# A change to a kernel

A Trainium2 kernel in raw Bass. Each change is traced through the code before it is run; then its result is given, and at the end why.

## The inputs

From the reference program:

~~~python
D_MODEL = 1024
BATCH = 1
SEQ = 512
DEPTH = 2
N_META = 16
EPS = 1e-6
A_HEADS = 4
A_WIDTH = D_MODEL
A_HEAD_DIM = A_WIDTH // A_HEADS
A_CHUNK = 64
B_WIDTH = D_MODEL
B_BLOCKS = 8
B_BLOCK_DIM = B_WIDTH // B_BLOCKS
B_CONV = 4
LRU_C = 8.0
C_HEADS = D_MODEL // 128
C_QK_DIM = D_MODEL // (2 * C_HEADS)
C_V_DIM = 2 * C_QK_DIM
ROT_DIM = C_QK_DIM // 4
ROPE_THETA = 500000.0
Q_BLOCK = 128
D_FF = 4 * D_MODEL
N_AB = (DEPTH + 1) // 2
N_C = DEPTH // 2
AB_SPLITS = [A_WIDTH, A_WIDTH, A_WIDTH, A_WIDTH, A_HEADS, A_HEADS, B_WIDTH, B_WIDTH]
AB_IN = sum(AB_SPLITS)
C_SPLITS = [C_HEADS * 2 * C_QK_DIM, C_HEADS * 2 * C_QK_DIM, C_HEADS * C_V_DIM]
C_IN = sum(C_SPLITS)
HEAD_DIM = 64
N_EVEN = (DEPTH + 1) // 2
N_ODD = DEPTH // 2
NORM_EPS = 1e-6
D_FF_2 = ((8 * D_MODEL // 3 + 255) // 256) * 256
POOL_WINDOWS = (2, 4, 8, 16)
POOL_GROUPS = len(POOL_WINDOWS)
POOL_WIDTH = D_MODEL // 4
POOL_GC = POOL_WIDTH // POOL_GROUPS
ATTN_Q_HEADS = (3 * D_MODEL // 4) // HEAD_DIM
def setup_inputs(seed=0):
    out = dict(first_inputs(seed))
    for name, value in second_inputs(seed + 1).items():
        if name != "x":
            out[name + "_2"] = value
    return out
def setup_inputs(seed=0):
    import zlib
    import numpy as np
    out = dict(_drawn_inputs(seed))
    spreads = {}
    factors = {'lru_b_r': 64.0,
     'lru_b_i': 52.262,
     'ev_sink_2': 8.0,
     'cv_dw_b_2': 6.577,
     'cv_ln_g_2': 4.577,
     'cv_ln_b_2': 26.56,
     'ssm_conv_b_2': 3.775,
     'ssm_D_2': 10.31,
     'ssm_norm_w_2': 5.222}
    for name, (base, spread) in spreads.items():
        noise = np.random.default_rng([zlib.crc32(name.encode()), seed]).standard_normal(out[name].shape)
        drawn = base * np.exp(spread * noise) if base else spread * noise
        out[name] = jnp.asarray(drawn.astype(out[name].dtype))
    for name, factor in factors.items():
        out[name] = (out[name] * factor).astype(out[name].dtype)
    return out
~~~

## The kernel

This version passes the check below. Parts that the changes do not touch are left out, as marked.

~~~python
import math
from contextlib import ExitStack
import numpy as np
import concourse.bass as bass
from concourse import mybir
P = 128
D = 1024
DT = D // P
META = 16
SEQ = 512
# ... lines 11 to 16 stand in the diff
ROT1, THETA1 = C_QK // 4, 500000.0
LAMBDA_INIT = 0.8 - 0.6 * math.exp(-0.3)
FF1_PARTS = [8, 8, 8, 8]
# ... lines 20 to 22 left out
HD = 64
# ... lines 24 to 27 left out
SSM_HEADS, SSM_GROUPS = 16, 4
EPS = 1e-6
BIG = 1e30
CHUNKS = {}
def _plan():
    n = 0
    def take(name, count):
# ... lines 35 to 41 stand in the diff
        take(f"mlp0_up{p}", f)
        take(f"mlp0_down{p}", 8)
    for name, count in (("cq", 8), ("ck", 8), ("cv", 8), ("c_out", 8)):
        take(name, count)
    for p, f in enumerate(FF1_PARTS):
# ... lines 47 to 53 left out
    for name, count in (("eu", 2), ("ek", 2), ("ev", 2), ("eq", 6), ("e_out", 8)):
# ... lines 55 to 57 left out
    for name, count in (("ga", 4), ("gb", 4), ("dt", 1), ("xbc", 16), ("z", 8), ("o_out_g", 8), ("o_out_y", 8)):
# ... lines 59 to 63 left out
VEC = {}
def _vecs():
    n = 0
    for name, cols in (("norm_mix", 16), ("norm_mlp", 16), ("norm_final", 8), ("mlstm_norm", 8), ("conv_w", 32),
                       ("conv_b", 8), ("b_r", 8), ("b_i", 8), ("lam", 8), ("subln", 1), ("norm_w_2", 96),
                       ("pool_scale", 2), ("dw_w", 4 * CONV_K), ("dw_b", 4), ("ln_g", 4), ("ln_b", 4),
                       ("sconv_w", 64), ("sconv_b", 16), ("ssm_d", 8), ("ssm_norm", 8), ("i_bias", 1),
                       ("f_bias", 1), ("a_log", 32), ("dt_bias", 32), ("sink", 12), ("c_lambda", 256)):
        VEC[name] = n
# ... lines 73 to 84 left out
def build(nc, xT, weights, vecs, mats, lru_w, pool_w, rope1, rope2, pool_inv, out):
    f32, f32r = mybir.dt.float32, mybir.dt.float32r
    ALU, ACT, AX = mybir.AluOpType, mybir.ActivationFunctionType, mybir.AxisListType
    tt, stt, ts = nc.vector.tensor_tensor, nc.vector.scalar_tensor_tensor, nc.vector.tensor_scalar
    mm = nc.tensor.matmul
    ctx = ExitStack()
    with ctx:
# ... lines 92 to 99 left out
        YH, YL = sb("y_hi", [P, DT, T1], f32r), sb("y_lo", [P, DT, T1], f32r)
# ... lines 101 to 104 left out
        ident = sb("ident", [P, P])
        MATS = sb("mats", [P, 8, P])
        mask_ge, mask_le, rot1, rot2 = (MATS[:, i, :] for i in range(4))
        dup = [MATS[:, 4 + i, :] for i in range(2)]
        rot_dup = [MATS[:, 6 + i, :] for i in range(2)]
        ones = sb("ones", [P, P])
        V = sb("vecs_sb", [P, VEC["end"]])
        PW = sb("pool_w_sb", [P, 2, P])
        ROPE = sb("rope_sb", [P, 2, T1])
        SM = sb("small", [P, 64])
        ident_b, mask_b = sb("ident_bf16", [P, P], mybir.dt.bfloat16), sb("mask_bf16", [P, P], mybir.dt.bfloat16)
        C_SUM = sb("c_sums", [P, 34])
        COL = sb("columns", [P, 144])
        RS, ACC = sb("scale", [P, T1]), sb("square_sum", [P, T1])
        ar_at = nc.sbuf_base
        AR = sb("arena", [P, 35 * T1])
# ... lines 121 to 125 left out
        mask_gb = sb("mask_ge_bf16", [P, P], mybir.dt.bfloat16)
        def area(at, tiles, width=T1):
            return AR[:, at * T1:at * T1 + tiles * width].rearrange("p (f t) -> p f t", t=width)
        G = ctx.enter_context(nc.psum_tensor("psum", [P, 8, 512], f32))
        GF = G[:, :, :].rearrange("p b n -> p (b n)")
# ... lines 131 to 136 left out
        def vec(name, i=0, rows=P):
            return V[0:rows, VEC[name] + i:VEC[name] + i + 1]
# ... lines 139 to 143 left out
        tile_done, psum_free = sem("tile_done"), sem("psum_free")
# ... lines 145 to 152 left out
        h_ready, h_high, h_low = sem("h_ready"), sem("h_high"), sem("h_low")
        silu_done = sem("silu_done")
        ones_ready = sem("ones_ready")
# ... lines 156 to 163 stand in the diff
            "e_pt", "e_ptc", "e_ptd", "e_pv", "e_o", "e_ot", "inv_loaded",
            "o_dt", "o_ab", "o_tr", "o_ft", "o_cv", "o_si", "o_xt", "o_xc", "o_cb", "o_cc", "o_xs", "o_of", "o_oe", "o_bc",
            "o_gp", "o_w", "o_m", "o_y", "o_yd", "o_z", "o_g", "o_gc", "o_mu", "o_xm", "o_sl")}
# ... lines 167 to 171 left out
        def acc(n, c):
            s = (n + c) % slots(n)
            return G[:, 2 * s:2 * s + 2, 0:T1 // 2] if is1(n) else G[:, s:s + 1, 0:T2]
        def toks(ap, n):
            return ap.rearrange("p (a t) -> p a t", a=2 if is1(n) else 1)
        def width(n):
            return T1 if is1(n) else T2
        def fours(eng, count, step, peel=False, start=0):
            full = count // 4
# ... lines 181 to 199 left out
        def pieces(c0, c1):
            return [(a, b) for a, b in ((c0, min(c1, 512)), (max(c0, 512), c1)) if a < b]
# ... lines 202 to 278 left out
        def product(pe, n, count, hi, lo, kt=8, start=0, follow=False, parts=None):
# ... lines 280 to 304 left out
        def act_idle(act, n, count, start=0):
            def step(i, c):
                if n + c + 2 + 4 * (i if isinstance(i, int) else 0) < N_CHUNKS:
                    split_high(act, n + 2, i, c)
            fours(act, count, step, peel=(n + count + 2 > N_CHUNKS), start=start)
# ... lines 310 to 318 left out
        def take_scaled(dve, n, count, dst, offset=0):
            w = width(n)
            take(dve, n, count, lambda ps, i, c: tt(toks(dst[:, 4 * i + c, offset:offset + w], n), ps,
                                                    toks(RS[:, 0:w], n), ALU.mult))
# ... lines 323 to 412 left out
        def root_dve(dve, name, w, scale=1.0):
# ... lines 414 to 850 left out
        def ffn_act(act, i):
            first_act(act, f"f{i}", CHUNKS[f"ffn{i}_up0"])
            for p, f in enumerate(FF2_PARTS):
                n = CHUNKS[f"ffn{i}_up{p}"]
                def work(j, c):
                    act.wait_ge(psum_free, 4 * j + n + c + 1 + 4)
# ... lines 857 to 859 left out
                    else:
                        nc.scalar.activation(YH[:, 2 * j + c // 2, 0:T2], SCR[:, c // 2, 0:T2],
                                             ACT.Copy).then_inc(h_high, 1)
# ... lines 863 to 872 left out
        def ffn_dve(dve, i):
            first_dve(dve, f"f{i}", CHUNKS[f"ffn{i}_up0"])
            for p, f in enumerate(FF2_PARTS):
                n, (s, _) = CHUNKS[f"ffn{i}_up{p}"], SPLIT_AT[f"ffn{i}_{p}"]
                u = i * sum(FF2_PARTS) + sum(FF2_PARTS[:p])
                def step(j, c):
                    if c % 2:
                        dve.wait_ge(silu_done, 2 * j + u + c // 2 + 1)
                    dve.wait_ge(tile_done, 4 * j + n + c + 1)
                    if c % 2 == 0:
                        tt(SCR[:, 2 + c // 2, 0:T2], acc(n, c)[:, 0, :], RS[:, 0:T2], ALU.mult).then_inc(psum_free, 1)
                        return
                    tt(SCR[:, c // 2, 0:T2], acc(n, c)[:, 0, :], SCR[:, 2 + c // 2, 0:T2],
                       ALU.mult).then_inc(psum_free, 1)
                    dve.drain()
                    dve.wait_ge(h_high, 2 * j + s + c // 2 + 1)
                    tt(YL[:, 2 * j + c // 2, 0:T2], SCR[:, c // 2, 0:T2], YH[:, 2 * j + c // 2, 0:T2],
                       ALU.subtract).then_inc(h_low, 1)
                fours(dve, 2 * f, step)
                if p == 0:
                    take_scaled(dve, CHUNKS[f"ffn{i}_down{p}"], 8, YF)
                elif p < len(FF2_PARTS) - 1:
                    take_scaled_add(dve, CHUNKS[f"ffn{i}_down{p}"], 8, YF, T2)
            def finish(ps, f, c):
                tt(ps, ps, RS[:, c], ALU.mult)
                dve.drain()
                return tt(YF[:, f, c], YF[:, f, c], ps, ALU.add)
# ... lines 900 to 910 stand in the diff
            dve.drain()
            ts(out, w, 1.0 / 15, None, ALU.mult)
            dve.drain()
# ... lines 914 to 919 stand in the diff
            dve.drain()
        XB = AR[:, 0:DT * (T1 + 3)].rearrange("p (f t) -> p f t", t=T1 + 3)
        XC, GATE = area(9, 2), area(11, 8)
        LRU_W = AR[:, 19 * T1:19 * T1 + 16 * P].rearrange("p (f m) -> p f m", m=P)
        RG, IG, AE, TH, UU, VV = (area(23 + i, 1)[:, 0, :] for i in range(6))
        DECAY = SM[:, 0:8]
        MQ, MK = area(11, 8), area(0, 8)
        def lru_act(act):
            nc.scalar.activation(SM[:, 8:16], V[:, VEC["lam"]:VEC["lam"] + 8], ACT.Abs)
            act.drain()
            nc.scalar.activation(SM[:, 16:24], SM[:, 8:16], ACT.Exp, scale=-1.0).then_inc(st["lru_sp"], 1)
            act_idle(act, CHUNKS["xb"], 8, start=1)
            def step(i, c):
                split_high(act, CHUNKS["gate"] + 2, i, c)
                act.wait_ge(psum_free, 4 * i + CHUNKS["gate"] + c + 1 + 4)
# ... lines 935 to 938 left out
            for f in range(DT):
# ... lines 940 to 943 left out
                nc.scalar.activation(IG, GF[:, 3072:3072 + T1], ACT.Sigmoid,
                                     bias=vec("b_i", f)).then_inc(st["lru_sg"], 1)
                act.drain()
                nc.scalar.activation(AE, RG, ACT.Exp, scale=DECAY[:, f:f + 1])
                nc.scalar.activation(TH, RG, ACT.Tanh, scale=DECAY[:, f:f + 1]).then_inc(st["lru_ex"], 1)
                nc.scalar.activation(SM[:, 62:63], ones[:, 0:1], ACT.Sqrt)
                act.wait_ge(st["lru_v"], f + 1)
                nc.scalar.activation(VV, UU, ACT.Sqrt, scale=-1.0).then_inc(st["lru_sq"], 1)
                split_high(act, CHUNKS["qk"] + 2, f // 2, 2 * (f % 2))
                act.wait_ge(h_ready, READY_AT["lru"] + f + 1)
                nc.scalar.activation(XH[:, f, :], SCR[:, 2 + f % 2, :], ACT.Copy).then_inc(h_high, 1)
# ... lines 955 to 972 left out
        def lru_dve(dve):
# ... lines 974 to 982 left out
            ts(DECAY, SM[:, 8:16], -LRU_C, None, ALU.mult).then_inc(st["lru_sp"], 1)
# ... lines 984 to 992 left out
            def projected(f, c):
                n = CHUNKS["qk"] + 2 * f + c
                dve.wait_ge(tile_done, n + 1)
                tt(toks((MQ, MK)[c][:, f, :], n), acc(n, 0), toks(RS[:, :], n), ALU.mult).then_inc(psum_free, 1)
            for f in range(DT):
# ... lines 998 to 1004 left out
                stt(UU, UU, 1.0, TH, ALU.add, ALU.mult).then_inc(st["lru_v"], 1)
# ... lines 1006 to 1018 left out
                tt(XL[:, f, :], SCR[:, 2 + f % 2, :], XH[:, f, :], ALU.subtract).then_inc(h_low, 1)
                projected(f, 1)
        def tail(j):
            return min(P, T1 - P * j)
        N_TT = (T1 + P - 1) // P
# ... lines 1024 to 1135 stand in the diff
                nc.scalar.activation(MK[:, 4 * i + c, :], MK[:, 4 * i + c, :], ACT.Sigmoid).then_inc(st["ml_og"], 1)
            fours(act, 8, step)
            act.wait_ge(st["ml_gate"], 1)
            heads_act(act, "mh", MQ, A_HEADS, 2, 0, 0, YH, T1,
# ... lines 1140 to 1190 stand in the diff
            for f in range(DT):
                last = tt(MQ[:, f, :], MQ[:, f, :], MK[:, f, :], ALU.mult)
            last.then_inc(st["ml_gate"], 1)
            heads_dve(dve, "mh", MQ, A_HEADS, 2, A_DIM, gains("mlstm_norm", 0), 0, 0, YH, YL, T1,
# ... lines 1195 to 1203 left out
        NEGM = [SM[:, 44 + 2 * i:46 + 2 * i] for i in range(2)]
        SUM0, SUM1 = C_SUM[:, 0:32], [C_SUM[:, 32 + i:33 + i] for i in range(2)]
        QT = T2 // P
        C_UNITS = [(h, i) for h in range(C_HEADS) for i in range(QT)]
        T_BANK, O_BANK = 6, 7
        C_SS, C_DEV, C_ROOT = (COL[:, 32 * i:32 * i + 32] for i in range(3))
# ... lines 1210 to 1217 left out
        def score_parts(n, c):
# ... lines 1219 to 1223 left out
            bank = 2 * (uses[c] % 3)
# ... lines 1225 to 1229 left out
        def rot_pe(pe, f):
            src = (QA, KA)[f // DT]
            pe.wait_ge(psum_free, CHUNKS["cq"] + f + 1 + 4)
# ... lines 1233 to 1259 left out
        def diff_pe(pe):
# ... lines 1261 to 1275 left out
            def scores(n):
                h, i = C_UNITS[n]
                t0 = META + P * i
                held = score_pairs(n)[-1] - 3
                if held >= 0:
                    pe.wait_ge(st["c_e"], unit_of_pair(held) + 1)
                for a in range(len(score_parts(n, 0))):
                    for c in range(2):
                        bank, k0, k1 = score_parts(n, c)[a]
                        rows = slice(C_QK * c, C_QK * c + C_QK)
                        mm(G[:, bank, 0:k1 - k0], QA[rows, h, t0:t0 + P], KA[rows, h, k0:k1], start=True, stop=k1 <= t0)
                for c in range(2):
                    bank, k0, _ = score_parts(n, c)[-1]
                    last = mm(G[:, bank, t0 - k0:t0 - k0 + P], ident_b[:, :], mask_b[:, :], start=False, stop=True)
                last.then_inc(st["c_s"], 1)
            def values(n):
                h, i = C_UNITS[n]
                pe.wait_ge(st["c_ptc"], transposed(n))
                if i == 0 and h:
                    pe.wait_ge(st["c_o"], h)
                out = G[:, O_BANK, P * i:P * i + P]
                mm(out, PT_META[:, P * i:P * i + P], VT_META[0:META, P * h:P * h + P], start=True, stop=False)
                for b in range(i + 1):
                    last = mm(out, PT[:, b, P * i:P * i + P], VT[:, b, P * h:P * h + P], start=False, stop=(b == i))
                if i == QT - 1:
                    last.then_inc(st["c_pv"], 1)
# ... lines 1302 to 1333 left out
        def diff_act(act):
# ... lines 1335 to 1381 left out
            def scaled(h):
                for i in range(2):
                    last = nc.scalar.activation(QA[:, h, P * i:P * i + P], QA[:, h, P * i:P * i + P], ACT.Copy,
                                                scale=C_ROOT[:, QT * h + i:QT * h + i + 1])
                last.then_inc(st["c_onl"], 1)
# ... lines 1387 to 1393 left out
        def diff_dve(dve):
# ... lines 1395 to 1416 left out
            def maxima(n):
                dve.wait_ge(st["c_s"], n + 1)
                h, i = C_UNITS[n]
                if i < 3:
                    bank = score_parts(n, 0)[0][0]
# ... lines 1422 to 1452 left out
            stt(C_DEV, C_SS, 1.0 / C_V, SUM0, ALU.mult, ALU.add).then_inc(st["c_dev"], 1)
# ... lines 1454 to 1457 left out
            def scaled(h):
                o = QA[:, h, 2 * P:4 * P].rearrange("p (j m) -> p j m", m=P)
                r = C_ROOT[:, QT * h + 2:QT * h + 4].rearrange("p (j m) -> p j m", m=1)
                tt(o, o, r.broadcast_to([P, 2, P]), ALU.mult).then_inc(st["c_onh"], 1)
            scaled(0)
            for h in range(C_HEADS):
# ... lines 1464 to 1466 left out
                stt(YL[:, h, 0:T2], G[:, h % 4, :], GAIN_C, YH[:, h, 0:T2], ALU.mult, ALU.subtract).then_inc(h_low, 1)
# ... lines 1468 to 1482 left out
        E_RAW = [AR[:, 33 * T1 + 2 * i:33 * T1 + 2 * i + 2] for i in range(2)]
        E_NEG, E_SUM, E_SINK, E_REC = (AR[:, 33 * T1 + 16 + 48 * i:33 * T1 + 64 + 48 * i] for i in range(4))
        NSINK = AR[:, 33 * T1 + 208:33 * T1 + 208 + Q_HEADS]
        NB = T2 // P
        E_PAIRS = Q_HEADS // 2
        E_UNITS = [(p, n) for p in range(E_PAIRS) for n in range(NB)]
        E_RING = (CHUNKS["eq"] + 2) // 2 % 2
        def band(n):
            return max(0, n - 1), min(NB - 1, n + 1)
        def band_width(n):
            return P * (band(n)[1] - band(n)[0] + 1)
        def copied(eng, u):
            if u >= 0:
                eng.wait_ge(st["e_ptd" if E_UNITS[u][1] in (1, 2) else "e_ptc"], 2 * (u // 4) + (1, 1, 2, 2)[u % 4])
        def score_bank(u):
            return 2 * ((u + E_RING) % 2)
        def even_pe(pe):
            first_halves(pe, "even", CHUNKS["eu"])
            def keys(f):
                pe.wait_ge(psum_free, CHUNKS["ek"] + f + 1 + 4)
# ... lines 1503 to 1507 left out
            def values_rows(f):
                pe.wait_ge(psum_free, CHUNKS["ev"] + f + 1 + 4)
# ... lines 1510 to 1512 left out
            def rotated(f):
                pe.wait_ge(psum_free, CHUNKS["eq"] + f + 1 + 4)
# ... lines 1515 to 1519 left out
            def scores(u):
                p, n = E_UNITS[u]
                b0, b1 = band(n)
                w = band_width(n)
                if u >= 2:
                    pe.wait_ge(st["e_e"], u - 1)
                else:
                    pe.wait_ge(psum_free, CHUNKS["eq"] + 4 + 2 * u + 4)
                if n == 0:
                    pe.wait_ge(st["e_rope"], p + 1)
                for c in range(2):
                    rows = slice(HD * c, HD * c + HD)
                    mm(G[:, score_bank(u) + c, 0:w], EQ[rows, p, P * n:P * n + P],
                       KD[rows, (2 * p + c) // GROUP, P * b0:P * b1 + P], start=True, stop=False)
# ... lines 1534 to 1551 left out
            def values(u):
                p, n = E_UNITS[u]
                b0, b1 = band(n)
                copied(pe, u)
                if n == 0:
                    if p >= 2:
                        pe.wait_ge(h_low, SPLIT_AT["e_attn"][0] + p - 1)
                    else:
                        pe.wait_ge(h_ready, READY_AT["e_pool"] + 1 + p)
                for c in range(2):
                    kv = (2 * p + c) // GROUP
                    for b in range(b0, b1 + 1):
                        last = mm(G[:, 6 + p % 2, P * n + HD * c:P * n + HD * c + HD],
                                  EPT[u % 2][:, c, P * (b - b0):P * (b - b0) + P], EVT[:, b, HD * kv:HD * kv + HD],
                                  start=(b == b0), stop=(b == b1))
                if n == NB - 1:
                    last.then_inc(st["e_pv"], 1)
# ... lines 1569 to 1605 left out
        def even_act(act):
# ... lines 1607 to 1620 left out
            def exponents(u):
# ... lines 1622 to 1626 left out
                for c in range(2):
                    at = 2 * u + c
                    last = nc.scalar.activation(EP[u % 2][:, c, 0:w], G[:, score_bank(u) + c, 0:w], ACT.Exp,
                                                bias=E_NEG[:, at:at + 1], scale=HD ** -0.5, accum_out=E_SUM[:, at:at + 1])
# ... lines 1631 to 1663 left out
            def turned(n, cos, sin):
                dve.wait_ge(tile_done, n + 1)
                tt(cos, acc(n, 0)[:, 0, :], E_COS, ALU.mult)
                tt(sin, acc(n, 0)[:, 0, :], E_SIN, ALU.mult).then_inc(psum_free, 1)
# ... lines 1668 to 1758 left out
        NDH = 2 * SSM_HEADS
        DTC, DTE, DTZ, DTW = (columns(128 * i, 4, NDH) for i in range(4))
        LDT, SE, COLB = (columns(512 + 128 * i, 4, NDH) for i in range(3))
        CS, OF, RK = columns(896, 3, 4, SSM_HEADS), columns(1088, 3, 2, SSM_HEADS), columns(1184, 3, NDH)
# ... lines 1763 to 1782 left out
        HG = SSM_HEADS // SSM_GROUPS
# ... lines 1784 to 1832 left out
            def scores(g):
                pe.wait_ge(st["o_si"], 16 + 1)
                for j in range(NB):
                    use = 7 * g + j
                    if use == 0:
                        pe.wait_ge(st["o_dt"], 5)
                        pe.wait_ge(st["o_xc"], DT)
                    if j >= 2:
                        pe.wait_ge(st["o_cc"], NB * g + j - 1)
                    elif g:
                        pe.wait_ge(st["o_oe"], 3 * g - 1 + j)
                    mm(G[:, ring(use), :], XBC[:, 8 + g, P * j:P * j + P], XBC[:, 12 + g, 0:T2], start=True,
                       stop=True).then_inc(st["o_cb"], 1)
# ... lines 1846 to 1859 left out
            def decays(h):
                if h == 0:
                    pe.wait_ge(psum_free, CHUNKS["z"] + 8 + 4)
                if h >= 2:
                    pe.wait_ge(st["o_w"], h - 1)
                for a, m in enumerate((mask_gb, mask_b)):
                    bank = 2 * (h % 2) + a
                    mm(G[:, bank, :], SELB[0:96, SSM_HEADS * a + h:SSM_HEADS * a + h + 1].broadcast_to([96, P]), SRB[0:96, :],
                       start=True, stop=False)
                    last = mm(G[:, bank, :].rearrange("p (j m) -> p j m", m=P), ident_b[:, :],
                              m[:, :].rearrange("p (j m) -> p j m", j=1).broadcast_to([P, NB, P]), start=False, stop=True)
                last.then_inc(st["o_bc"], 1)
# ... lines 1872 to 1977 left out
            def decays(h):
                act.wait_ge(st["o_bc"], h + 1)
                if h >= 2:
                    act.wait_ge(st["o_m"], h - 1)
                w = W[h % 2]
                for a in range(2):
                    for j in range(NB):
                        last = nc.scalar.activation(w[:, a, j, :], G[:, 2 * (h % 2) + a, P * j:P * j + P], ACT.Exp,
                                                    bias=COLB[:, j, SSM_HEADS * a + h:SSM_HEADS * a + h + 1])
                last.then_inc(st["o_w"], 1)
# ... lines 1988 to 2297 left out
def _chunks(w, k0, kt, columns):
    m = len(columns) * P if isinstance(columns, list) else columns.stop - columns.start
    if isinstance(columns, list):
        cols = np.concatenate([np.arange(c, c + P) for c in columns])
        part = w[k0:k0 + kt * P][:, cols]
    else:
        part = w[k0:k0 + kt * P, columns]
    nt = (m + P - 1) // P
    full = np.zeros((DT * P, nt * P), w.dtype)
    full[0:kt * P, 0:m] = part
    return full.reshape(DT, P, nt, P).transpose(2, 1, 0, 3).reshape(nt, P, DT * P)
def pack_weights(x):
    out = np.zeros((N_CHUNKS, P, DT * P), np.float32)
    def put(name, *args):
# ... lines 2312 to 2322 stand in the diff
        at = 0
        for p, f in enumerate(FF1_PARTS):
            put(f"mlp{l}_up{p}", x["mlp_w1"][l], 0, 8, slice(at * P, (at + f) * P))
            put(f"mlp{l}_down{p}", x["mlp_w2"][l], at * P, f, slice(0, D))
# ... lines 2327 to 2350 left out
def pack_vectors(x):
    v = np.zeros((P, VEC["end"]), np.float32)
    def put(name, a):
        a = np.asarray(a).reshape(-1, P).T
        v[:, VEC[name]:VEC[name] + a.shape[1]] = a
    for name, key in (("norm_mix", "norm_mix"), ("norm_mlp", "norm_mlp"), ("norm_final", "norm_final"),
                      ("mlstm_norm", "mlstm_norm"), ("conv_w", "lru_conv_w"), ("conv_b", "lru_conv_b"),
                      ("b_r", "lru_b_r"), ("b_i", "lru_b_i"), ("lam", "lru_lambda"), ("subln", "c_subln"),
                      ("norm_w_2", "norm_w_2"), ("pool_scale", "ev_pool_scale_2"), ("dw_w", "cv_dw_w_2"),
                      ("dw_b", "cv_dw_b_2"), ("ln_g", "cv_ln_g_2"), ("ln_b", "cv_ln_b_2"),
                      ("sconv_w", "ssm_conv_w_2"), ("sconv_b", "ssm_conv_b_2"), ("ssm_norm", "ssm_norm_w_2")):
# ... lines 2362 to 2368 stand in the diff
    v[:, VEC["c_lambda"]:VEC["c_lambda"] + 256] = x["c_lambda"][0].reshape(-1)
    return v
def constants():
    m = np.zeros((9, P, P), np.float32)
    r, c = np.arange(P)[:, None], np.arange(P)[None, :]
    m[0] = np.eye(P)
# ... lines 2375 to 2390 left out
    def tables(t, rot, theta, inv=None):
# ... lines 2392 to 2400 left out
        for base in (0, 64):
            for part in range(2):
                rows = slice(base + part * half, base + (part + 1) * half)
# ... lines 2404 to 2408 left out
    for g, w in enumerate(POOL_W):
        count = np.clip(t + w - w // 2, 0, T2) - np.clip(t - w // 2, 0, T2)
# ... lines 2411 to 2423 left out
def kernel(**inputs):
# ... lines 2425 to 2428 left out
    args = [nc.dram_tensor(k, a.shape, mybir.dt.from_np(a.dtype), kind="ExternalInput").ap() for k, a in data.items()]
# ... lines 2430 to 2433 left out
~~~

## The check

Each version is built for the chip and then run in the instruction-level simulator with its race detector on. The run must end, and the outputs must be finite and agree with the reference within bounds. A version can fail by a data race, a semaphore race, a deadlock, NaN or inf, wrong values, a read of memory that it has not written, or a refusal by the build. The simulator fills memory that was never written with NaN and refuses most reads of bytes that still belong to an earlier tile. The race detector takes semaphore waits and drains, with what follows from them, as order. Queue order serves between TensorE's matmuls and transposes, except in the row-tile case below; on another engine it does not order a compute instruction's write after an earlier compute instruction's read, whatever the distance. It also counts as data races, when nothing orders them, two engines on one PSUM bank and 32-partition quadrant, reads included; two matmuls from different row tiles of one tiling mode into one bank and quadrant; and two Pool instructions in which different Q7 cores both read or both write the same 16 partitions, the cores being counted from each operand's start partition. A wait on an engine's compute instruction covers its earlier compute instructions. Most reads of SBUF or PSUM bytes last written under another tensor's name are refused, padding included.

## Change 1, to the kernel above

~~~diff
--- before.py
+++ after.py
@@ -11,6 +11,7 @@
 T1 = META + SEQ
 T2 = SEQ
 A_HEADS, A_DIM = 4, 256
+F_ROW = 32
 CONV1 = 4
 LRU_C = 8.0
 C_HEADS, C_QK, C_V = 8, 64, 128
@@ -35,7 +36,7 @@
         nonlocal n
         CHUNKS[name] = n
         n += count
-    for name, count in (("xb", 8), ("gate", 8), ("qk", 16), ("gi", 1), ("gf", 1), ("v", 8),
+    for name, count in (("xb", 8), ("gate", 8), ("qk", 16), ("gif", 1), ("v", 8),
                         ("o", 8), ("out_lru", 8), ("out_mlstm", 8)):
         take(name, count)
     for p, f in enumerate(FF1_PARTS):
@@ -156,8 +157,8 @@
         out_done = sem("out_done")
         st = {k: sem(k) for k in (
             "lru_w", "lru_sp", "lru_xc", "lru_ps", "lru_sg", "lru_ex", "lru_v", "lru_sq", "lru_h", "lru_ge",
-            "ml_gate", "ml_abs", "ml_m", "ml_em", "ml_tr", "ml_col", "ml_vt", "ml_vc", "ml_bc", "ml_bcc",
-            "ml_s", "ml_dg", "ml_d", "ml_p", "ml_pv", "ml_h", "ml_sig", "ml_rc", "ml_og",
+            "ml_gate", "ml_abs", "ml_m", "ml_em", "ml_tr", "ml_col", "ml_vt", "ml_vc", "ml_bc", "ml_bk",
+            "ml_s", "ml_o", "ml_d", "ml_p", "ml_pv", "ml_h", "ml_gx", "ml_rc", "ml_og",
             "c_lam", "c_lex", "c_mask", "c_rot", "c_rope", "c_vt", "c_vc", "c_s", "c_mx", "c_e", "c_pd", "c_pt",
             "c_ptc", "c_pv", "c_o", "c_ss", "c_dev", "c_sq", "c_root", "c_onl", "c_onh", "c_ot",
             "e_pool", "e_pm", "e_dup", "e_kd", "e_rot", "e_rope", "e_vt", "e_vc", "e_mask", "e_s", "e_mx", "e_e", "e_sk",
@@ -900,11 +901,13 @@
             dve.drain()
             close_dve(dve, f"f{i}p", finish, YF, gains("norm_w_2", FFN_NORM[i] + 1), 0.5)
         FFN_NORM = [0, 4, 6, 10]
-        def log1p(dve, out, e, z, w):
+        def log1p(dve, out, e, z, w, between=None):
             ts(z, e, 2.0, None, ALU.add)
             dve.drain()
             nc.vector.reciprocal(w, z)
             dve.drain()
+            if between:
+                between(0)
             tt(z, e, w, ALU.mult)
             dve.drain()
             tt(w, z, z, ALU.mult)
@@ -914,6 +917,8 @@
             for k in (13, 11, 9, 7, 5, 3):
                 stt(out, out, 1.0 / k, w, ALU.add, ALU.mult)
                 dve.drain()
+                if between and k == 9:
+                    between(1)
             stt(out, out, 1.0, z, ALU.add, ALU.mult)
             dve.drain()
             ts(out, out, 2.0, None, ALU.mult)
@@ -1024,112 +1029,162 @@
         QA, KA, VF = area(0, 8), area(8, 8), area(26, 8)
         VT = AR[:, 16 * T1:16 * T1 + 4 * D].rearrange("p (j m) -> p j m", m=D)
         VT_META = AR[:, 24 * T1:24 * T1 + D]
-        def vt_pe(pe, done, copied, n_end, v):
-            pe.wait_ge(psum_free, n_end + 4)
-            for f in range(DT):
+        VW = A_DIM + 1
+        MVT = AR[:, 19 * T1:19 * T1 + 4 * A_HEADS * VW].rearrange("p (j h m) -> p j h m", h=A_HEADS, m=VW)
+        MVT_REST = AR[:, 8 * T1:8 * T1 + A_HEADS * VW].rearrange("p (h m) -> p h m", m=VW)
+        MV = [area(27 + i, 1)[:, 0, :] for i in range(2)]
+        GI, RE, RBS, RL, EMR = (area(i, 1)[0:A_HEADS, 0, :] for i in (29, 31, 34, 10, 33))
+        GX, FE, FZ, FW, FL, FB = (area(i, 1)[F_ROW:F_ROW + A_HEADS, 0, :] for i in (30, 31, 32, 33, 10, 34))
+        NMR = ACC[0:A_HEADS, :]
+        ACOL = SM[:, 0:8 * N_TT]
+        DM, PM = ([area(a + i, 1)[:, 0, 0:512] for i in range(2)] for a in (29, 31))
+        HO = [AR[:, 33 * T1 + 264 * i:33 * T1 + 264 * i + A_DIM] for i in range(2)]
+        FLOOR = [SM[:, 48 + i:49 + i] for i in range(2)]
+        ML_UNITS = [(h, i) for h in range(A_HEADS) for i in (3, 4, 2, 0, 1)]
+        N_UNITS = len(ML_UNITS)
+        def decay_col(h, j, r=P):
+            return ACOL[0:r, 8 * j + h:8 * j + h + 1]
+        def v_rows(h, j):
+            return MVT[:, j, h, :] if j < 4 else MVT_REST[0:META, h, :]
+        def mlstm_pe(pe):
+            product(pe, CHUNKS["gif"], 1, YH, YL, follow=True)
+            def turned(f):
+                pe.wait_ge(psum_free, CHUNKS["v"] + f + 1 + 4)
                 if f >= 2:
-                    pe.wait_ge(copied, f - 1)
+                    pe.wait_ge(st["ml_vc"], f - 1)
                 bank = 2048 + 1024 * (f % 2)
                 last = None
                 for j in range(N_TT):
                     last = nc.tensor.transpose(GF[0:tail(j), bank + P * j:bank + P * j + P],
-                                               v[:, f, P * j:P * j + tail(j)], ident[:, :])
-                last.then_inc(done, 1)
-        def vt_act(act, done, copied, vt, rest):
+                                               MV[f % 2][:, P * j:P * j + tail(j)], ident[:, :])
+                last.then_inc(st["ml_vt"], 1)
             for f in range(DT):
-                bank = 2048 + 1024 * (f % 2)
-                act.wait_ge(done, f + 1)
-                nc.scalar.activation(vt[:, 0:4, P * f:P * f + P],
-                                     GF[:, bank:bank + 512].rearrange("p (j m) -> p j m", m=P), ACT.Copy)
-                nc.scalar.activation(rest[0:META, P * f:P * f + P], GF[0:META, bank + 512:bank + 640],
-                                     ACT.Copy).then_inc(copied, 1)
-        MV = area(27, 8)
-        MVT = AR[:, 19 * T1:19 * T1 + 4 * D].rearrange("p (j m) -> p j m", m=D)
-        MVT_REST = AR[:, 8 * T1:8 * T1 + D]
-        GI, GX, RE, RZ, RW, RL, RB = (area(i, 1)[0:A_HEADS, 0, :] for i in (19, 20, 21, 22, 23, 10, 24))
-        NMR, EMR = ACC[0:A_HEADS, :], area(33, 1)[0:A_HEADS, 0, :]
-        NMB, EMB, DM, PM0, RC, PM1, RC2 = (area(i, 1)[:, 0, :] for i in (10, 27, 28, 29, 30, 31, 32))
-        ACOL = SM[:, 0:20]
-        def mlstm_pe(pe):
-            for s, count in (("gi", 1), ("gf", 1), ("v", 8)):
-                product(pe, CHUNKS[s], count, YH, YL, follow=True)
+                product(pe, CHUNKS["v"] + f, 1, YH, YL, follow=True)
+                if f == 1:
+                    pe.wait_ge(st["lru_sg"], DT)
+                if 0 < f < DT - 1:
+                    turned(f - 1)
             pe.wait_ge(st["ml_m"], 1)
-            pe.wait_ge(st["lru_sg"], DT)
+            pe.wait_ge(st["ml_em"], 1)
+            pe.wait_ge(st["ml_vc"], DT - 2)
             last = None
             for j in range(N_TT):
-                last = nc.tensor.transpose(GF[0:tail(j), 2048 + 4 * j:2048 + 4 * j + 4],
-                                           GI[:, P * j:P * j + tail(j)], ident[0:A_HEADS, 0:A_HEADS])
+                for c, row in enumerate((GI, EMR)):
+                    last = nc.tensor.transpose(G[0:tail(j), 7, 64 + 8 * j + 4 * c:64 + 8 * j + 4 * c + 4],
+                                               row[:, P * j:P * j + tail(j)], ident[0:A_HEADS, 0:A_HEADS])
             last.then_inc(st["ml_tr"], 1)
+            turned(DT - 2)
             pe.wait_ge(st["ml_col"], 1)
-            vt_pe(pe, st["ml_vt"], st["ml_vc"], CHUNKS["v"] + 8, MV)
-            pe.wait_ge(st["ml_em"], 1)
+            turned(DT - 1)
+            def spread_rows(n):
+                h, i = ML_UNITS[n]
+                w = tail(i)
+                if n >= 2:
+                    pe.wait_ge(st["ml_d"], n - 1)
+                mm(G[:, 2 + n % 2, 0:2 * w].rearrange("p (a t) -> p a t", a=2),
+                   ident[0:A_HEADS, h:h + 1].broadcast_to([A_HEADS, P]),
+                   NMR[:, P * i:P * i + w].rearrange("p (a t) -> p a t", a=1).broadcast_to([A_HEADS, 2, w]),
+                   start=True, stop=False)
+                mm(G[:, 2 + n % 2, w:2 * w], ident_b[:, :], mask_gb[:, 0:w], start=False,
+                   stop=True).then_inc(st["ml_bc"], 1)
+            def scores(n):
+                h, i = ML_UNITS[n]
+                w = tail(i)
+                if n >= 2:
+                    pe.wait_ge(st["ml_p"], n - 1)
+                for j in range(i + 1):
+                    r = tail(j)
+                    for e in range(2):
+                        last = mm(G[0:r, n % 2, w * j:w * j + w], MK[:, 2 * h + e, P * j:P * j + r],
+                                  MQ[:, 2 * h + e, P * i:P * i + w], start=(e == 0), stop=(e == 1))
+                last.then_inc(st["ml_s"], 1)
+            def values(n):
+                h, i = ML_UNITS[n]
+                w = tail(i)
+                pe.wait_ge(st["ml_p"], n + 1)
+                if n >= 2:
+                    pe.wait_ge(st["ml_o"], n - 1)
+                for j in range(i + 1):
+                    last = mm(G[0:w, 4 + n % 2, 0:VW], PM[n % 2][0:tail(j), w * j:w * j + w], v_rows(h, j),
+                              start=(j == 0), stop=(j == i))
+                last.then_inc(st["ml_pv"], 1)
+            def back(n):
+                w = tail(ML_UNITS[n][1])
+                pe.wait_ge(st["ml_o"], n + 1)
+                if n >= 2:
+                    pe.wait_ge(st["ml_h"], n - 1)
+                for e in range(2):
+                    last = nc.tensor.transpose(G[:, 6 + n % 2, P * e:P * e + w], HO[n % 2][0:w, P * e:P * e + P],
+                                               ident[0:w, 0:w])
+                last.then_inc(st["ml_bk"], 1)
+            pe.wait_ge(psum_free, CHUNKS["v"] + 8 + 4)
+            spread_rows(0)
+            spread_rows(1)
+            scores(0)
             pe.wait_ge(st["ml_vc"], DT)
-            for h in range(A_HEADS):
-                if h:
-                    pe.wait_ge(st["ml_sig"], h)
-                last = None
-                for row, bank in ((NMR, 0), (EMR, 1024)):
-                    for a, b in pieces(0, T1):
-                        last = mm(GF[:, bank + a:bank + b], ident[0:A_HEADS, h:h + 1].broadcast_to([A_HEADS, P]),
-                                  row[:, a:b], start=True, stop=True)
-                last.then_inc(st["ml_bc"], 1)
-                for j in range(N_TT):
-                    s, r = N_TT * h + j, tail(j)
-                    if j == 0:
-                        pe.wait_ge(st["ml_bcc"], h + 1)
-                    else:
-                        pe.wait_ge(st["ml_p"], s)
-                    for a, b in pieces(P * j, T1):
-                        for e in range(2):
-                            last = mm(GF[0:r, a:b], MK[:, 2 * h + e, P * j:P * j + r], MQ[:, 2 * h + e, a:b],
-                                      start=(e == 0), stop=(e == 1))
-                    last.then_inc(st["ml_s"], 1)
-                    pe.wait_ge(st["ml_p"], s + 1)
-                    p = (PM0, PM1)[s % 2]
-                    if h and j == 0:
-                        pe.wait_ge(st["ml_h"], h)
-                    for a, b in pieces(P * j, T1):
-                        end = (3 if b <= 512 else 4)
-                        for e in range(2):
-                            v = MVT[:, j, :] if j < 4 else MVT_REST
-                            mm(GF[:, 2048 + 1024 * e + a:2048 + 1024 * e + b],
-                               v[0:r, (2 * h + e) * P:(2 * h + e + 1) * P], p[0:r, a:b],
-                               start=(j == 0), stop=(j == end))
-                        last = mm(GF[:, 1024 + a:1024 + b], ones[0:r, :], p[0:r, a:b],
-                                  start=(j == 0), stop=(j == end))
-                last.then_inc(st["ml_pv"], 1)
-            pe.wait_ge(st["ml_h"], A_HEADS)
-            product(pe, CHUNKS["o"], 8, YH, YL)
+            for n in range(N_UNITS):
+                if n + 2 < N_UNITS:
+                    spread_rows(n + 2)
+                if n + 1 < N_UNITS:
+                    scores(n + 1)
+                values(n)
+                if n:
+                    back(n - 1)
+            product(pe, CHUNKS["o"], 1, YH, YL, follow=True)
+            back(N_UNITS - 1)
+            for f in range(1, 4):
+                product(pe, CHUNKS["o"] + f, 1, YH, YL, follow=True)
+            product(pe, CHUNKS["o"] + 4, 4, YH, YL, follow=True)
             heads_pe(pe, A_HEADS, 2, 0, 0, T1,
                      lambda k: product(pe, CHUNKS["out_lru"] + 2 * k, 2, XH, XL, follow=k > 0))
             product(pe, CHUNKS["out_mlstm"], 8, YH, YL, parts=SPLIT_AT["mh"][0])
         def mlstm_act(act):
-            act_idle(act, CHUNKS["gi"], 1)
-            act_idle(act, CHUNKS["gf"], 1)
-            act.wait_ge(psum_free, CHUNKS["gf"] + 1 + 4)
-            nc.scalar.activation(RE, GX, ACT.Abs)
+            act_idle(act, CHUNKS["gif"], 1)
+            act.wait_ge(st["ml_gx"], 1)
+            nc.scalar.activation(FE, GX, ACT.Abs)
             act.drain()
-            nc.scalar.activation(RE, RE, ACT.Exp, scale=-1.0).then_inc(st["ml_abs"], 1)
-            act_idle(act, CHUNKS["v"], 8)
-            vt_act(act, st["ml_vt"], st["ml_vc"], MVT, MVT_REST)
+            nc.scalar.activation(FE, FE, ACT.Exp, scale=-1.0).then_inc(st["ml_abs"], 1)
+            def turned(f):
+                bank = 2048 + 1024 * (f % 2)
+                cols = slice(P * (f % 2), P * (f % 2) + P)
+                act.wait_ge(st["ml_vt"], f + 1)
+                nc.scalar.activation(MVT[:, :, f // 2, cols],
+                                     GF[:, bank:bank + 512].rearrange("p (j m) -> p j m", m=P), ACT.Copy)
+                nc.scalar.activation(MVT_REST[0:META, f // 2, cols], GF[0:META, bank + 512:bank + 640],
+                                     ACT.Copy).then_inc(st["ml_vc"], 1)
+            for f in range(DT):
+                act_idle(act, CHUNKS["v"] + f, 1)
+                if 0 < f < DT - 1:
+                    turned(f - 1)
             act.wait_ge(st["ml_m"], 1)
             nc.scalar.activation(EMR, RL, ACT.Exp).then_inc(st["ml_em"], 1)
-            for h in range(A_HEADS):
-                act.wait_ge(st["ml_bc"], h + 1)
-                nc.scalar.activation(NMB, GF[:, 0:T1], ACT.Copy)
-                if h:
-                    act.wait_ge(st["ml_rc"], h)
-                nc.scalar.activation(EMB, GF[:, 1024:1024 + T1], ACT.Copy).then_inc(st["ml_bcc"], 1)
-                act.drain()
-                for j in range(N_TT):
-                    s, r, c0 = N_TT * h + j, tail(j), P * j
-                    a = ACOL[0:r, 4 * j + h:4 * j + h + 1]
-                    act.wait_ge(st["ml_dg"], s + 1)
-                    if c0 + r < T1:
-                        nc.scalar.activation(DM[0:r, c0 + r:T1], NMB[0:r, c0 + r:T1], ACT.Exp, bias=a)
-                    nc.scalar.activation(DM[0:r, c0:c0 + r], DM[0:r, c0:c0 + r], ACT.Exp).then_inc(st["ml_d"], 1)
-                act.wait_ge(st["ml_pv"], h + 1)
-                nc.scalar.activation(RC, GF[:, 1024:1024 + T1], ACT.Abs).then_inc(st["ml_sig"], 1)
+            turned(DT - 2)
+            turned(DT - 1)
+            def decays(n):
+                h, i = ML_UNITS[n]
+                w = tail(i)
+                act.wait_ge(st["ml_bc"], n + 1)
+                if n >= 2:
+                    act.wait_ge(st["ml_p"], n - 1)
+                for j in range(i):
+                    nc.scalar.activation(DM[n % 2][:, w * j:w * j + w], G[:, 2 + n % 2, 0:w], ACT.Exp,
+                                         bias=decay_col(h, j))
+                nc.scalar.activation(DM[n % 2][0:w, w * i:w * i + w], G[0:w, 2 + n % 2, w:2 * w], ACT.Exp,
+                                     bias=decay_col(h, i, w)).then_inc(st["ml_d"], 1)
+            def scaled(n):
+                w = tail(ML_UNITS[n][1])
+                act.wait_ge(st["ml_rc"], n + 1)
+                if n >= 2:
+                    act.wait_ge(st["ml_bk"], n - 1)
+                nc.scalar.activation(HO[n % 2][0:w, :], G[0:w, 4 + n % 2, 0:A_DIM], ACT.Copy,
+                                     scale=FLOOR[n % 2][0:w, :]).then_inc(st["ml_o"], 1)
+            act.wait_ge(st["ml_col"], 1)
+            decays(0)
+            decays(1)
+            for n in range(N_UNITS):
+                if n + 2 < N_UNITS:
+                    decays(n + 2)
+                scaled(n)
             def step(i, c):
                 split_high(act, CHUNKS["o"] + 2, i, c)
                 act.wait_ge(psum_free, 4 * i + CHUNKS["o"] + c + 1 + 4)
@@ -1140,51 +1195,90 @@
                       lambda k: act_idle(act, CHUNKS["out_lru"] + 2 * k - 2, 2))
             tail_act(act, CHUNKS["out_mlstm"], "mlp0", [H[:, f, :] for f in range(DT)], T1, True)
         def mlstm_dve(dve):
-            for s, row, bias in (("gi", GI, "i_bias"), ("gf", GX, "f_bias")):
-                dve.wait_ge(tile_done, CHUNKS[s] + 1)
-                tt(toks(row, 0), acc(CHUNKS[s], 0)[0:A_HEADS, :, :], toks(RS[0:A_HEADS, :], 0), ALU.mult)
-                dve.drain()
-                ts(row, row, vec(bias, 0, A_HEADS), None, ALU.add).then_inc(psum_free, 1)
+            n, rows = CHUNKS["gif"], slice(F_ROW, F_ROW + A_HEADS)
+            dve.drain()
+            dve.wait_ge(tile_done, n + 1)
+            tt(toks(GX, 0), acc(n, 0)[rows, :, :], toks(RS[rows, :], 0), ALU.mult)
+            tt(toks(GI, 0), acc(n, 0)[0:A_HEADS, :, :], toks(RS[0:A_HEADS, :], 0), ALU.mult).then_inc(psum_free, 1)
+            dve.drain()
+            ts(GX, GX, V[rows, VEC["f_bias"]:VEC["f_bias"] + 1], None, ALU.add).then_inc(st["ml_gx"], 1)
+            ts(GI, GI, vec("i_bias", 0, A_HEADS), None, ALU.add)
+            nc.vector.memset(MVT[:, :, :, A_DIM:VW], 1.0)
+            nc.vector.memset(MVT_REST[0:META, :, A_DIM:VW], 1.0)
+            nc.vector.tensor_copy(ident_b[:, :], ident[:, :])
+            nc.vector.tensor_copy(mask_gb[:, :], mask_ge)
+            def value(f):
+                c = CHUNKS["v"] + f
+                if f >= 2:
+                    dve.wait_ge(st["ml_vt"], f - 1)
+                dve.wait_ge(tile_done, c + 1)
+                tt(toks(MV[f % 2], 0), acc(c, 0), toks(RS[:, :], 0), ALU.mult).then_inc(psum_free, 1)
             dve.wait_ge(st["ml_abs"], 1)
             dve.drain()
-            log1p(dve, RL, RE, RZ, RW)
-            take_scaled(dve, CHUNKS["v"], 2, MV)
-            stt(RL, GX, 0.0, RL, ALU.min, ALU.subtract)
-            dve.drain()
-            nc.vector.tensor_tensor_scan(RB, ones[0:A_HEADS, 0:1].broadcast_to([A_HEADS, T1]), RL, 0.0,
-                                         ALU.mult, ALU.add)
-            dve.drain()
-            tt(GI, GI, RB, ALU.subtract)
+            log1p(dve, FL, FE, FZ, FW, value)
+            stt(FL, GX, 0.0, FL, ALU.min, ALU.subtract)
+            dve.drain()
+            nc.vector.tensor_tensor_scan(FB, ones[rows, 0:1].broadcast_to([A_HEADS, T1]), FL, 0.0, ALU.mult, ALU.add)
+            dve.drain()
+            nc.vector.tensor_copy(RBS, FB)
+            dve.drain()
+            value(2)
+            tt(GI, GI, RBS, ALU.subtract)
             dve.drain()
             nc.vector.tensor_tensor_scan(RE, GI, GI, 0.0, ALU.max, ALU.max)
             dve.drain()
-            tt(RL, RB, RE, ALU.add)
+            tt(RL, RBS, RE, ALU.add)
             ts(NMR, RE, -1.0, None, ALU.mult)
             dve.drain()
             ts(RL, RL, -1.0, 88.0, ALU.mult, ALU.min).then_inc(st["ml_m"], 1)
-            take_scaled(dve, CHUNKS["v"] + 2, 6, MV[:, 2:8, :])
+            for f in range(3, DT):
+                value(f)
             dve.wait_ge(st["ml_tr"], 1)
-            nc.vector.tensor_copy(ACOL[:, 0:16], GF[:, 2048:2064])
-            nc.vector.tensor_copy(ACOL[0:META, 16:20], GF[0:META, 2064:2068]).then_inc(st["ml_col"], 1)
-            for h in range(A_HEADS):
-                dve.wait_ge(st["ml_bcc"], h + 1)
-                for j in range(N_TT):
-                    s, r, c0 = N_TT * h + j, tail(j), P * j
-                    dve.drain()
-                    stt(DM[0:r, c0:c0 + r], NMB[0:r, c0:c0 + r], ACOL[0:r, 4 * j + h:4 * j + h + 1],
-                        mask_ge[0:r, 0:r], ALU.add, ALU.add).then_inc(st["ml_dg"], 1)
-                    dve.wait_ge(st["ml_d"], s + 1)
-                    dve.wait_ge(st["ml_s"], s + 1)
-                    stt((PM0, PM1)[s % 2][0:r, c0:T1], GF[0:r, c0:T1], A_DIM ** -0.5, DM[0:r, c0:T1],
-                        ALU.mult, ALU.mult).then_inc(st["ml_p"], 1)
-                dve.wait_ge(st["ml_sig"], h + 1)
-                tt(RC, RC, EMB, ALU.max).then_inc(st["ml_rc"], 1)
-                dve.drain()
-                nc.vector.reciprocal(RC2, RC)
-                dve.drain()
-                for e in range(2):
-                    last = tt(MQ[:, 2 * h + e, :], GF[:, 2048 + 1024 * e:2048 + 1024 * e + T1], RC2, ALU.mult)
-                last.then_inc(st["ml_h"], 1)
+            w = 8 * (N_TT - 1)
+            nc.vector.tensor_copy(ACOL[:, 0:w], G[:, 7, 64:64 + w])
+            nc.vector.tensor_copy(ACOL[0:META, w:w + 8], G[0:META, 7, 64 + w:72 + w]).then_inc(st["ml_col"], 1)
+            def weighted(n):
+                h, i = ML_UNITS[n]
+                w, full = tail(i), min(i + 1, 4)
+                dve.wait_ge(st["ml_d"], n + 1)
+                dve.wait_ge(st["ml_s"], n + 1)
+                if n >= 2:
+                    dve.wait_ge(st["ml_pv"], n - 1)
+                last = stt(PM[n % 2][:, 0:w * full], G[:, n % 2, 0:w * full], A_DIM ** -0.5, DM[n % 2][:, 0:w * full],
+                           ALU.mult, ALU.mult)
+                if i == 4:
+                    last = stt(PM[n % 2][0:w, 4 * w:5 * w], G[0:w, n % 2, 4 * w:5 * w], A_DIM ** -0.5,
+                               DM[n % 2][0:w, 4 * w:5 * w], ALU.mult, ALU.mult)
+                last.then_inc(st["ml_p"], 1)
+            def shares(n):
+                h, i = ML_UNITS[n]
+                w = tail(i)
+                dve.wait_ge(st["ml_pv"], n + 1)
+                if n >= 2:
+                    dve.wait_ge(st["ml_o"], n - 1)
+                total = G[0:w, 4 + n % 2, A_DIM:VW]
+                ts(FLOOR[n % 2][0:w, :], total, -1.0, None, ALU.mult)
+                dve.drain()
+                stt(FLOOR[n % 2][0:w, :], total, ACOL[0:w, 8 * i + 4 + h:8 * i + 5 + h], FLOOR[n % 2][0:w, :],
+                    ALU.max, ALU.max)
+                dve.drain()
+                nc.vector.reciprocal(FLOOR[n % 2][0:w, :], FLOOR[n % 2][0:w, :]).then_inc(st["ml_rc"], 1)
+            def taken(n):
+                h, i = ML_UNITS[n]
+                w = tail(i)
+                dve.wait_ge(st["ml_bk"], n + 1)
+                nc.vector.tensor_copy(MQ[:, 2 * h:2 * h + 2, P * i:P * i + w],
+                                      G[:, 6 + n % 2, 0:2 * P].rearrange("p (e t) -> p e t", e=2)[:, :, 0:w]
+                                      ).then_inc(st["ml_h"], 1)
+            dve.drain()
+            weighted(0)
+            for n in range(N_UNITS):
+                if n + 1 < N_UNITS:
+                    weighted(n + 1)
+                shares(n)
+                if n:
+                    taken(n - 1)
+            taken(N_UNITS - 1)
             take_scaled(dve, CHUNKS["o"], 8, MK)
             dve.drain()
             dve.wait_ge(st["ml_og"], DT)
@@ -2312,11 +2406,13 @@
         c = _chunks(*args)
         out[CHUNKS[name]:CHUNKS[name] + len(c)] = c
     w = x["ab_w_in"][0]
-    out[CHUNKS["qk"]:CHUNKS["gi"]:2] = _chunks(w, 0, 8, slice(0, 1024))
-    out[CHUNKS["qk"] + 1:CHUNKS["gi"]:2] = _chunks(w, 0, 8, slice(1024, 2048))
-    for name, a, b in (("v", 2048, 3072), ("o", 3072, 4096), ("gi", 4096, 4100),
-                       ("gf", 4100, 4104), ("xb", 4104, 5128), ("gate", 5128, 6152)):
+    out[CHUNKS["qk"]:CHUNKS["gif"]:2] = _chunks(w, 0, 8, slice(0, 1024))
+    out[CHUNKS["qk"] + 1:CHUNKS["gif"]:2] = _chunks(w, 0, 8, slice(1024, 2048))
+    for name, a, b in (("v", 2048, 3072), ("o", 3072, 4096), ("xb", 4104, 5128), ("gate", 5128, 6152)):
         put(name, w, 0, 8, slice(a, b))
+    gates = np.zeros((D, P), np.float32)
+    gates[:, 0:A_HEADS], gates[:, F_ROW:F_ROW + A_HEADS] = w[:, 4096:4100], w[:, 4100:4104]
+    put("gif", gates, 0, 8, slice(0, P))
     put("out_mlstm", x["ab_w_out"][0], 0, 8, slice(0, D))
     put("out_lru", x["ab_w_out"][0], D, 8, slice(0, D))
     for l in range(2):
@@ -2362,7 +2458,7 @@
         put(name, x[key])
     put("ssm_d", np.repeat(x["ssm_D_2"][0], HD))
     v[0:A_HEADS, VEC["i_bias"]] = x["ab_if_bias"][0, 0:A_HEADS]
-    v[0:A_HEADS, VEC["f_bias"]] = x["ab_if_bias"][0, A_HEADS:]
+    v[F_ROW:F_ROW + A_HEADS, VEC["f_bias"]] = x["ab_if_bias"][0, A_HEADS:]
     v[:, VEC["a_log"]:VEC["a_log"] + 32] = x["ssm_A_log_2"][0].reshape(-1)
     v[:, VEC["dt_bias"]:VEC["dt_bias"] + 32] = x["ssm_dt_bias_2"][0].reshape(-1)
     v[:, VEC["sink"]:VEC["sink"] + Q_HEADS] = x["ev_sink_2"][0]
~~~

### Trace

1. The diff, hunk by hunk.
- `F_ROW = 32`: new start partition for the forget gate.
- `_plan`: `("gi", 1), ("gf", 1)` becomes `("gif", 1)`, so every chunk number from `v` on falls by one.
- `st`: drops `ml_bcc`, `ml_dg`, `ml_sig`; adds `ml_bk`, `ml_o`, `ml_gx`.
- `log1p`: a `between` callback, called twice.
- mLSTM areas: `MVT` (257 columns a head), `MVT_REST`, two `MV` tiles, gate rows at partitions 0 and 32, `DM`, `PM`, `HO`, `FLOOR`, `ACOL`.
- `mlstm_pe`, `mlstm_act`, `mlstm_dve`: 20 units (head, query tile). Scores use banks 0-1, decays 2-3, values 4-5, transposes back 6-7.
- `pack_weights` and `pack_vectors`: forget gate columns and forget bias move to 32..35.

2. Space in the arena, with T1 = 528. `MVT` starts at 10032 and has 4*4*257 = 4112 elements, ending at 14144, below 27*528 = 14256 where `MV[0]` starts. `MVT_REST` is 4224..5252, below area 10 at 5280. `HO` ends at 17424+264+256 = 17944, below area 34 at 17952. `ACOL` is `SM[:, 0:40]` and `FLOOR` is columns 48-49. No overlap among live pieces.

3. Are the gate rows legal? `tt(toks(GX, 0), acc(n, 0)[rows...], toks(RS[rows...], 0)` has PSUM and SBUF inputs, both at 32. The F-row operations all start at 32; `tensor_copy(RBS, FB)` carries the result to 0 with one input. Weights and bias land at the same rows. Closed.

4. Do V transposes and products deadlock? At f=1 PE issues product v+1, then `turned(0)`, which needs `value(0)`, called inside `log1p` after `ml_abs`. `value(2)` waits `ml_vt` 1, from `turned(0)`. At f=3 `turned(2)` waits `ml_vc` 1, given by ACT's `turned(0)` at its f=1. `value(7)` waits `ml_vt` 6, from `turned(5)` at f=6. ACT then takes `ml_m`, raised before `value(3)`. The last two turns follow in the same order on both engines. Closed by these counts.

5. Bank 7 receives the gate columns at 64..104. PE waits `ml_vc` at DT-2 = 6, so ACT has read turn 5 from banks 6-7. Turn 6 goes to banks 4-5, and turn 7 waits `ml_col`. Closed.

6. Units 0, 1, 10, 19. `spread_rows(n)` waits `ml_d` n-1, so ACT has read that bank for n-2; `scores(n)` waits `ml_p` n-1; `values(n)` waits `ml_p` n+1 and `ml_o` n-1; `back(n)` waits `ml_o` n+1 and `ml_h` n-1. For unit 10 these are 9, 9, 11/9 and 11/9. ACT's `decays(2)` needs `ml_bc` 3 and `ml_p` 1; `spread_rows(2)` needs `ml_d` 1, already raised by `decays(0)`. No cycle. At n=19 `values(19)` waits `ml_p` 20, which covers DVE's score read and, through `ml_d`, ACT's decay read, before product `o` writes low banks.

7. Unwritten bytes or write-after-read? For i=4, w=16: `DM` columns 0..64 are full, and the fifth block is written and read at rows 0:16 only. The ones column is memset before `ml_p`. `FLOOR` reuse waits `ml_o`. `PM` reuse waits `ml_pv`. `taken(n)` overwrites only the query columns that `scores(n)` read, after `ml_bk`. `HO` reuse waits `ml_bk`. ACT's read of `GX` is drained before `DM[1]` overwrites it. Closed.

8. Is the accumulation sound? The Trainium skill's PSUM page says `first_mm` clears bits over a bank and its written quadrants. Score groups for successive j close before the next starts; the decay mask matmul adds onto w..2w, whose bits the first matmul set. `FLOOR` is max(-total, exp row, total), the absolute-value floor. Sound.

9. The chunk shift. Plan before: 8+8+16+1+1+8+8+8+8 = 66; after: 65. Later printed groups are even: mlp0 4*(8+8) = 64, c parts 32, `eu`, `ek`, `ev` 2 each. Lines 47 to 53 are left out, but the change does not alter them, so `eq` changes parity. Who depends on parity? `acc` takes `(n + c) % slots(n)`, which is indifferent. `E_RING = (CHUNKS["eq"] + 2) // 2 % 2` is not: it rounds to an aligned bank pair.

10. Which parity did `eq` have? `scores(u)` for u<2 waits `CHUNKS["eq"] + 4 + 2 * u + 4`: with the offset 4, unit 0 follows release of chunks through eq+3, unit 1 through eq+5. That fits unit 0 in the banks of eq+2, eq+3 and unit 1 in those of eq+4, eq+5, if four slots are banks 0-3. `slots` itself is left out; four agrees with the offset and with values in 6-7. For even eq the formula names exactly those pairs, so the passing version fits even eq, and the new eq is odd.

11. New trips. Take eq = 4k+1: eq+2 = 4k+3, `E_RING` = 1, unit 0 gets banks 2 and 3. Chunk eq+5 = 4k+6 lies in bank 2. Take eq = 4k+3: `E_RING` = 0, unit 0 gets banks 0 and 1; chunk eq+5 = 4k+8 lies in bank 0. In both, unit 0's first head shares a bank with chunk eq+5, yet it waits only for eq+3.

12. Does another wait cover it? `if n == 0: pe.wait_ge(st["e_rope"], p + 1)` asks for pair 0's rotation only, which depends on chunk eq, not eq+5. DVE's `turned` reads chunk eq+5 twice and only then increments `psum_free`. If product eq+5 precedes `scores(0)`, PE can write the bank during that read; if it follows, the product waits for its ring predecessor eq+1, not for ACT's exponent read. A call of `rotated(5)` ahead of `scores(0)` would cover it through its wait eq+6+4; that order is in left-out lines. However, unit 0's weaker wait and `E_RING` itself serve a purpose only when scores start before every q chunk is freed.

13. Other parity users: the SSM `decays(0)` waits for all of `z`; mLSTM waits `CHUNKS["v"] + 8 + 4`. These close.

14. The rewritten mLSTM holds. The serious fault is remote from it: removing one chunk leaves the even layer's score pair misaligned with the product ring, so bank accesses by PE and DVE (or ACT) lack order. The Trainium skill's PSUM page makes two engines on one bank and quadrant a collision, and a race is expected before any wrong value is compared. The left-out call order in `even_pe` keeps this short of certain.

Verdict before the run: it fails with a data race (chance of passing: 30 in 100).

### Result

The version failed with a data race.

~~~text
PsumBankConflict: PSUM bank conflict (core 0): DVE READ(psum) and the earlier PE WRITE(psum) both use PSUM bank 0, partitions 0-31, and nothing orders them: the earlier instruction is PE instruction #12242 and engine DVE is only synchronized with PE instructions through #12238.
Prior Instruction I-23653 :  PE Matmult out=[dt.float32@psum_set+128:[[4096, 128], [1, 128]]] in=[dt.bfloat16@mask_bf16_set:[[128, 128], [1, 128]], dt.bfloat16@ident_bf16_set:[[128, 128], [1, 128]]] start_tensor_calc=False stop_tensor_calc=True tile_size=(128, 128) tile_position=(0, 0) 
Current Instruction I-9018 : DVE TensorTensor wait:S[tile_done]>=305 out=[dt.float32@y_space_50_set+4752:[[8448, 128], [1, 512]]] in=[dt.float32@psum_set:[[4096, 128], [1, 512]], dt.float32@y_space_50_set+3168:[[8448, 128], [1, 512]]] op=AluOpType.mult 
~~~

## Trying a fix

Step 11 found it. DVE waits `tile_done` 305, chunk 304 = eq+5, so eq is 299 and `E_RING` 0. The PE line is a mask matmul of `scores(0)` in bank 0, which itself waits only for eq+3. Both first units need eq+5 freed.

~~~diff
--- before.py
+++ after.py
@@ -1619,5 +1619,5 @@
                     pe.wait_ge(st["e_e"], u - 1)
                 else:
-                    pe.wait_ge(psum_free, CHUNKS["eq"] + 4 + 2 * u + 4)
+                    pe.wait_ge(psum_free, CHUNKS["eq"] + 6 + 4)
                 if n == 0:
                     pe.wait_ge(st["e_rope"], p + 1)
~~~

Count eq+6+4 is reached when `turned` has read chunk 304 twice, so no q product is still being read when unit 0 writes. Unit 1 already waited for it. A cycle is unlikely: DVE reached that read synchronized with PE only through #12238, before #12242. What remains is another parity dependence in left-out lines, such as the first `e_out` chunk, now in bank 1 instead of 2, or the SSM ring. Chance of passing: 83 in 100.

The patched version passed the check.

The pass confirms that unit 0 lacked order after chunk eq+5, and that the longer wait brings no deadlock; the patched version was not run on a chip. The patch cures the fault. "Both first units need eq+5 freed" is false: unit 1, in banks 2 and 3, needs eq+4. "Only for eq+3" omits the `e_rope` wait. Unit 0's start before the last q release is given up; with eq at 299, an `E_RING` of 1 would instead put unit 0 in banks 2 and 3.

## Why change 1 failed

A literal `psum_free` count by itself protects a hand-placed bank only if it covers the release of the last chunk that `acc` put there. At eq = 300 the ring was 1: unit 0 had banks 2 and 3, which held chunks 302 and 303, within its wait. At 299 that pairing is lost. A chip is harmed too: by the PSUM page this pair on one bank and quadrant is a collision, and the scores can replace unread q values.

The trace in hindsight. Steps 10 to 12 decided it, and the second case of step 11 is the one that holds. The other counts recompute too: 66 and 65 chunks, the arena ends, and the semaphore values for units 10 and 19. Step 9's "Later printed groups are even" is false of `dt`, which has one chunk; it comes after `eq`, so it does not touch eq's parity.

Steps 9 and 10 rested on left-out lines for eq's parity and `slots`; step 12 left the call order in `even_pe` open. The result settles that `scores(0)` can run before chunk eq+5 is freed. The clean verdict on the mLSTM rewrite is supported by the patched version, which keeps it unchanged and passed.

To carry over. When a change alters the number of chunks in a shared PSUM ring, recompute, for each later hand-placed bank, which chunk last used it and whether the literal wait count, or another wait before the use, covers that chunk's release; parity formulas such as `E_RING` may hold only for one remainder.
